# A change to a kernel

A Trainium2 kernel in Tile. Each change is traced through the code before it is run; then its result is given, and at the end why.

## The inputs

From the reference program:

~~~python
D_MODEL = 1024
BATCH = 1
SEQ = 512
DEPTH = 2
D_FF = 2816
EPS = 1e-6
N_EVEN = (DEPTH + 1) // 2
N_ODD = DEPTH // 2
GLA_HEADS = 4
GLA_VAL = D_MODEL // 2
GLA_DV = GLA_VAL // GLA_HEADS
GLA_DK = GLA_DV // 2
GLA_KEY = GLA_HEADS * GLA_DK
GLA_GATE_RANK = 16
GLA_TAU = 16.0
GLA_CHUNK = 64
POOL_WINDOWS = (2, 4, 8, 16)
POOL_GROUPS = 4
POOL_WIDTH = D_MODEL // 2
POOL_GDIM = POOL_WIDTH // POOL_GROUPS
IN0_WIDTH = 2 * GLA_KEY + 2 * GLA_VAL + GLA_GATE_RANK + POOL_WIDTH
NSA_HDIM = 64
NSA_HEADS = D_MODEL // NSA_HDIM
NSA_KV_GROUPS = 2
NSA_HPG = NSA_HEADS // NSA_KV_GROUPS
NSA_KV = NSA_KV_GROUPS * NSA_HDIM
CMP_BLOCK = 32
CMP_STRIDE = 16
CMP_HIDDEN = 256
SLC_BLOCK = 64
SLC_TOP = 16
WINDOW = 512
Q_BLOCK = 128
IN1_WIDTH = NSA_HEADS * NSA_HDIM + 6 * NSA_KV + 3 * NSA_HEADS
NEG = -1e30
FORCE = 1e4
kernel_name = "hybrid_gla_pool_nsa_macaron"
_first_inputs = setup_inputs
~~~

The reference program's inputs, by name, type and shape:

~~~text
x: float32 [1, 512, 1024]
norm_ffn1: float32 [2, 1024]
ffn1_wg: float32 [2, 1024, 2816]
ffn1_wu: float32 [2, 1024, 2816]
ffn1_wd: float32 [2, 2816, 1024]
norm_mix: float32 [2, 1024]
norm_ffn2: float32 [2, 1024]
ffn2_wg: float32 [2, 1024, 2816]
ffn2_wu: float32 [2, 1024, 2816]
ffn2_wd: float32 [2, 2816, 1024]
a_w_in: float32 [1, 1024, 2064]
a_gate_w2: float32 [1, 16, 256]
a_gate_b: float32 [1, 256]
a_gla_norm: float32 [1, 128]
a_pool_w: float32 [1, 4, 128, 128]
a_pool_scale: float32 [1, 512]
a_w_out: float32 [1, 1024, 1024]
c_w_in: float32 [1, 1024, 1840]
c_cmp_pe: float32 [1, 32, 64]
c_cmpk_w1: float32 [1, 2048, 256]
c_cmpk_w2: float32 [1, 256, 64]
c_cmpv_w1: float32 [1, 2048, 256]
c_cmpv_w2: float32 [1, 256, 64]
c_w_out: float32 [1, 1024, 1024]
final_norm: float32 [1024]
~~~

## The kernel

This version passes the check below. Parts that the changes do not touch are left out, as marked.

~~~python
from contextlib import ExitStack
import concourse.bass as bass
import concourse.tile as tile
from concourse import mybir
F32 = mybir.dt.float32
F32R = mybir.dt.float32r
BF = mybir.dt.bfloat16
U32 = mybir.dt.uint32
AF = mybir.ActivationFunctionType
OP = mybir.AluOpType
AX = mybir.AxisListType
PSUM = bass.MemoryType.PSUM
T = 512
# ... lines 14 to 36 stand in the diff
        out.append(((nm,), 1024, True))
    for i in range(4):
        out.append((("v", i), 1024, True))
    for i in (3, 2, 1, 0):
        out.append((("p", i), 1024, True))
    for i in range(4):
        out.append((("gg", i), 1024, True))
# ... lines 44 to 47 left out
    for nm in ("kc", "vc"):
# ... lines 49 to 65 left out
def _build(ctx, tc, nc, a, stages):
    if stages is None:
        stages = ("f0", "m0", "f1", "f2", "m1", "f3", "fin")
    pool = lambda name, bufs=1, **kw: tc.tile_pool(name=name, bufs=bufs, **kw)
    cst = ctx.enter_context(pool("cst"))
    res = ctx.enter_context(pool("res"))
    xp = ctx.enter_context(pool("xp", 8))
    wp = ctx.enter_context(pool("wp", 3))
    npl = ctx.enter_context(pool("npl", 1))
    ctx.enter_context(tc.manual_schedule())
    V, S, P, TE = nc.vector, nc.scalar, nc.gpsimd, nc.tensor
# ... lines 77 to 81 left out
    vec = cst.tile([128, -(-N_VEC // 64) * 64], F32, name="vec")
    ident = cst.tile([128, 128], F32, name="ident")
# ... lines 84 to 86 left out
    zero = cst.tile([128, 64], F32, name="zero")
    V.memset(zero, 0.0)
    V.memset(mhalf, -0.5)
    ones_r = cst.tile([128, 128], F32R, name="ones_r")
    V.tensor_copy(ones_r, ones)
    warm = cst.tile([1, 64], F32, name="warm")[:, 0:1]
    S.activation(warm, ones[0:1, 0:1], AF.Silu)
    units = [u for u in unit_shapes()]
    def used(key):
        if key[0] in ("g", "u", "d"):
            return f"f{key[1]}" in stages
        if key[0] in ("kc", "vc", "ks", "kw", "vsw", "w1", "qq", "co"):
            return "m1" in stages
        return "m0" in stages
    offs, off = [], 0
    for key, n, sp in units:
        offs.append(off)
        off += 128 * n
    sel = [i for i, (key, n, sp) in enumerate(units) if used(key)]
    class Stream:
        def __init__(self):
            self.i = self.nd = self.ncv = 0
            self.pool_lo = False
            self.raw, self.hi, self.lo = {}, {}, {}
        def dma_parts(self, parts):
            key, n, sp = units[sel[0]]
            t = wp.tile([128, 1024], F32, name="wr", bufs=NRAW)
            src = bass.AP(tensor=a["wts"].tensor, offset=a["wts"].offset + offs[sel[0]], ap=[[n, 128], [1, n]])
            self.raw[0] = t
            self.nd = 1
            for c in range(parts):
                c = slice(n * c // parts, n * (c + 1) // parts)
                nc.sync.dma_start(t[:, c], src[:, c])
                yield
        def dma(self, upto):
            while self.nd < min(upto, len(sel)):
                j = self.nd
                if j >= NRAW:
# ... lines 125 to 161 stand in the diff
                self.half(512)
        def next(self, *key):
            j = self.i
            assert units[sel[j]][0] == key, (units[sel[j]][0], key)
            self.i += 1
            self.dma(j + 1)
            self.conv(j + 1)
            return self.hi.pop(j, None), self.lo.pop(j, None), self.raw.pop(j)
        def pump(self, ahead=2):
            self.dma(self.i + ahead)
            self.conv(self.i + ahead)
            self.dma(self.i + 5)
    W = Stream()
    class Norm:
        def __init__(self, gi):
            self.gi = gi
# ... lines 178 to 190 stand in the diff
            else:
                sq = npl.tile([128, T], F32, name="sq", bufs=2)
                S.activation(sq, h[k], AF.Square)
                eng.tensor_tensor(self.ssum, self.ssum, sq, op=OP.add)
            self.n += 1
        def add(self, k):
            self.split(k)
            self.square(k)
        def add_final(self, k, c):
            g = vec[:, self.gi * 8 + k:self.gi * 8 + k + 1]
            if k < KB - 1:
                self.square(k)
                S.activation(h[k], h[k], AF.Copy, scale=g)
                return
            if c.start == 0:
                self.last = npl.tile([128, T], F32, name="sq", bufs=2)
                self.hg = npl.tile([128, T], F32, name="rstd")
            S.activation(self.last[:, c], h[k][:, c], AF.Square)
            if c.stop == T:
                V.tensor_scalar(self.hg, h[k], g, None, op0=OP.mult)
        def finish1(self, ps):
            self.rcol = rms_cols(self.ssum, 1.0 / D, ps)
            self.dg = rms_diag(self.rcol)
# ... lines 214 to 233 stand in the diff
    def rms_rows(dg, ps, pool_, name, bufs):
        TE.matmul(ps, ones_r, dg[0], start=True, stop=False)
        TE.matmul(ps, ones_r, dg[1], start=False, stop=True)
        t = pool_.tile([128, T], F32, name=name, bufs=bufs)
        S.activation(t, ps, AF.Copy)
        return t
    def mm3(out, wh, wl, xh, xl, first, last):
        TE.matmul(out, wh, xh, start=first, stop=False)
        TE.matmul(out, wh, xl, start=False, stop=False)
        TE.matmul(out, wl, xh, start=False, stop=last)
    def proj(out, w, nm, ncol=128, mid=None):
        hi, lo, _ = w
        for k in range(KB):
            if k == 6 and mid:
# ... lines 248 to 322 stand in the diff
            early = c.enter_context(ExitStack())
            se = early.enter_context(pool("m0e", 1, reuse_waits="tile"))
            ps = c.enter_context(pool("m0p", 2, space=PSUM, reuse_waits="tile"))
            cmask = sb.tile([128, 128], F32, name="cmask")
            nc.sync.dma_start(cmask, a["gmask"])
            gw2 = sb.tile([48, 256], F32, name="gw2")
# ... lines 329 to 332 left out
            P.memset(smask, 1.0)
            P.memset(smask[:, 0:T:64], 0.0)
            attT = []
            for i in range(4):
                t = sb.tile([128, T], F32, name=f"attT{i}")
                P.memset(t, 0.0)
                attT.append(t)
            def pj():
                return ps.tile([128, T], F32, name="pj", bufs=2)
            def at():
                return ps.tile([128, T], F32, name="at", bufs=2)
            pgr = ps.tile([128, T], F32, name="po", bufs=3)
            ghl = W.next("gr")[0]
            for k in range(KB):
                TE.matmul(pgr[0:48, :], ghl[:, k * 48:(k + 1) * 48], nm.xh[k], start=k == 0, stop=False,
                          skip_group_check=True)
                TE.matmul(pgr[0:16, :], ghl[:, k * 48:k * 48 + 16], nm.xl[k], start=False, stop=k == KB - 1,
                          skip_group_check=True)
            W.pump()
            nm.finish1(at())
            pk0 = pj()
            proj(pk0, W.next("k0"), nm)
            rstd = nm.finish2(at())
            rcol = nm.rcol
            grT = se.tile([48, T], F32, name="grT")
            V.tensor_mul(grT, pgr[0:48, :], rstd[0:48, :])
            kT, qT = [], []
            def evac(name, p, scale=None):
                t = se.tile([128, T], F32, name=name)
                if scale is None:
                    V.tensor_mul(t, p, rstd)
                else:
                    V.scalar_tensor_tensor(t, p, scale, rstd, op0=OP.mult, op1=OP.mult)
                return t
            kT.append(evac("kT0", pk0))
            W.pump()
            pk1 = pj()
            proj(pk1, W.next("k1"), nm)
            kT.append(evac("kT1", pk1))
            W.pump()
            bT, kend, qdec, kinv, dec = [], [], [], [], []
            zz = []
            for b in range(2):
                pz = at()
                TE.matmul(pz, gw2[:, b * 128:(b + 1) * 128], grT, start=True, stop=True)
                z = sb.tile([128, T], F32, name="w", bufs=5)
                S.activation(z, pz, AF.Identity, bias=vec[:, C_GATEB + b:C_GATEB + b + 1])
                na = sb.tile([128, T], F32, name="w", bufs=5)
                V.scalar_tensor_tensor(na, z, -1.0, z, op0=OP.mult, op1=OP.min)
                S.activation(na, na, AF.Exp)
                zz.append((z, na))
            for b in range(2):
                z, na = zz[b]
                S.activation(na, na, AF.Ln, bias=one_c[:, 0:1])
                V.scalar_tensor_tensor(z, z, 0.0, na, op0=OP.min, op1=OP.subtract)
# ... lines 388 to 398 left out
            for b in range(2):
# ... lines 400 to 403 left out
                e2 = sb.tile([128, T], F32, name="w", bufs=5)
# ... lines 405 to 432 left out
            for i in range(4):
                hi, lo, _ = W.next("v", i)
# ... lines 435 to 459 left out
            sl = c.enter_context(pool("m0l", 1, reuse_waits="tile"))
# ... lines 461 to 469 left out
            sg = {}
            def gproj(i):
# ... lines 472 to 475 left out
                sg[i] = sl.tile([128, T], F32, name="sg", bufs=2)
# ... lines 477 to 480 left out
            def pproj(i):
# ... lines 482 to 485 left out
                src, step = x, 1
                for q in range(i + 1):
                    dst = wsum[2 + i % 2] if q == i else wsum[q % 2]
                    P.tensor_tensor(dst[:, 16:], src[:, 16:], src[:, 16 - step:16 - step + T], op=OP.add)
                    src, step = dst, step * 2
                win[i] = (x, src)
                W.pump()
            def pmean(i):
                x, src = win[i]
                t = sb.tile([128, T], F32, name="w", bufs=5)
                V.scalar_tensor_tensor(t, src[:, 16:], 1.0 / (2 << i), x[:, 16:], op0=OP.mult, op1=OP.subtract)
                t2 = sb.tile([128, 64], F32, name="pd2", bufs=2)[:, 0:16]
# ... lines 498 to 500 left out
                pl = sl.tile([128, T], F32R, name="pl")
# ... lines 502 to 553 left out
                r_ = rms_rows(og[hd][3], ps.tile([128, T], F32, name="pn", bufs=1), sb, "w", 5)
# ... lines 555 to 601 left out
            def out(d, pd, w, ks_):
                hi, lo, _ = w
                for k in ks_:
                    mm3(pd, hi[:, k * 128:(k + 1) * 128], lo[:, k * 128:(k + 1) * 128], mh[k], ml[k], k == 7, k == 3)
# ... lines 606 to 621 left out
    def mixer1(nm, nxt):
        with ExitStack() as c:
            sb = c.enter_context(pool("m1s", 1, reuse_waits="tile"))
# ... lines 625 to 645 left out
            op_ = c.enter_context(pool("m1o", 1, reuse_waits="tile"))
            o = [op_.tile([128, T], F32, name=f"o{m}") for m in range(KB)]
            aq = c.enter_context(pool("m1u", 1, reuse_waits="tile"))
# ... lines 649 to 687 left out
            def values(tb, part, bank=None):
                if part == 0:
                    pvs[tb] = bank or ps.tile([128, T], F32, name="O", bufs=2)
                p = pvs[tb]
                hi, lo, _ = vsw[part]
                for k in range(VPART[part], VPART[part + 1]):
                    c = slice((k - VPART[part]) * 304, (k - VPART[part] + 1) * 304)
                    xh, xl = nm.xh[k][:, tb * 128:(tb + 1) * 128], nm.xl[k][:, tb * 128:(tb + 1) * 128]
                    mm3(p[:, 0:304], xh, xl, hi[:, c], lo[:, c], k == 0, k == KB - 1)
# ... lines 697 to 706 left out
            with ExitStack() as c2:
                s2 = c2.enter_context(pool("m1t", 1, reuse_waits="tile"))
                ps = c2.enter_context(pool("m1p", 2, space=PSUM, reuse_waits="tile"))
# ... lines 710 to 715 left out
                    return ps.tile([128, T], F32, name="pn", bufs=2)
# ... lines 717 to 779 left out
                    u = aq.tile([62, 256], F32, name="gu", bufs=2)
# ... lines 781 to 825 left out
                pk = ps.tile([128, T], F32, name="T", bufs=2)
# ... lines 827 to 860 left out
            ps = c.enter_context(pool("m1q", 1, space=PSUM, reuse_waits="tile"))
            att_ = c.enter_context(ExitStack())
            at_ = att_.enter_context(pool("m1a", 1, reuse_waits="tile"))
# ... lines 864 to 870 left out
                bk = ps.tile([128, T], F32, name="S", bufs=3)
# ... lines 872 to 890 left out
                    St[u] = at_.tile([128, 64], F32, name="st", bufs=3)[:, 0:16]
                    Pt[u] = at_.tile([128, 1280], F32, name="P", bufs=3)
# ... lines 893 to 910 left out
                bk = ps.tile([128, T], F32, name="T", bufs=2)
# ... lines 912 to 951 left out
                    p = ps.tile([128, T], F32, name="S", bufs=3)
# ... lines 953 to 974 left out
                    p = ps.tile([128, T], F32, name="S", bufs=3)
# ... lines 976 to 1079 left out
            sp = c.enter_context(pool("m1x", 1, reuse_waits="tile"))
# ... lines 1081 to 1094 left out
    first = W.dma_parts(4)
# ... lines 1096 to 1103 left out
    nm = Norm(gains[stages[0]])
# ... lines 1105 to 1112 left out
    for i, s in enumerate(stages):
        if s == "fin":
            with ExitStack() as c:
                ps = c.enter_context(pool("zp", 8, space=PSUM, reuse_waits="tile"))
                ob_ = c.enter_context(pool("zo", 1, reuse_waits="tile"))
# ... lines 1118 to 1120 left out
                def sums(x, first):
                    for tb in range(4):
                        TE.matmul(p[:, tb:tb + 1], x[:, tb * 128:(tb + 1) * 128], ones[:, 0:1],
                                  start=first and tb == 0, stop=not first, skip_group_check=True)
# ... lines 1125 to 1135 left out
                var = npl.tile([128, 64], F32, name="var", bufs=2)[:, 0:4]
                V.tensor_scalar(var, p[:, 0:4], 1.0 / D, EPS, op0=OP.mult, op1=OP.add)
                rc = npl.tile([128, 64], F32, name="rc", bufs=2)[:, 0:4]
# ... lines 1139 to 1153 left out
        last = i == len(stages) - 1
        nxt = Norm(gains[stages[i + 1]] if not last else 0)
        sp = last or stages[i + 1] != "fin"
# ... lines 1157 to 1162 left out
        nm = nxt
# ... lines 1164 to 1169 left out
    A = lambda n: np.asarray(i[n])
# ... lines 1171 to 1175 left out
    fs = [sum(PARTS[:p]) for p in range(len(PARTS))]
    wout, cout = A("a_w_out")[0], A("c_w_out")[0]
    w1 = [A("c_cmpk_w1")[0], A("c_cmpv_w1")[0]]
    for key, n, sp in unit_shapes():
# ... lines 1180 to 1189 left out
        elif t in ("q0", "q1", "k0", "k1"):
# ... lines 1191 to 1201 left out
        elif t in ("kc", "vc", "ks", "kw"):
# ... lines 1203 to 1216 left out
    wts = np.concatenate(parts)
# ... lines 1218 to 1224 left out
    rc = np.stack([f(1) / np.minimum(np.arange(16) + 1, 2 << g).astype(f) for g in range(4)]).reshape(1, 64)
    vec = np.concatenate(
        [col(A("norm_ffn1")[0]), col(A("norm_ffn1")[1]), col(A("norm_mix")[0]), col(A("norm_mix")[1]),
         col(A("norm_ffn2")[0]), col(A("norm_ffn2")[1]), col(A("final_norm")),
         col(A("a_gate_b")[0]), col(A("a_gla_norm")[0]), col(A("a_pool_scale")[0]), vany, rowm, pe, w2[0], w2[1],
         np.repeat(rc, 128, 0)], axis=1).astype(f)
# ... lines 1231 to 1237 left out
        hi = (b & np.uint32(0xFFFFF000)).view(f)
# ... lines 1239 to 1241 left out
        hi, lo = split(-slopes[n] * t.astype(f))
        sh, sl = split(np.full(T, slopes[n], f))
# ... lines 1244 to 1274 left out
~~~

## The check

Each version is built for the chip and then run in the instruction-level simulator with its race detector on. The run must end, and the outputs must be finite and agree with the reference within bounds. A version can fail by a data race, a semaphore race, a deadlock, NaN or inf, wrong values, a read of memory that it has not written, or a refusal by the build. The simulator fills memory that was never written with NaN and refuses most reads of bytes that still belong to an earlier tile. Tile gives a tile its slot at its first write; tiles of one tag take their slots in the order in which the code first writes them, while other ready work may be reordered; a deadlock over slots is found when the kernel is built. The race detector takes semaphore waits and drains, with what follows from them, as order. Queue order serves between TensorE's matmuls and transposes, except in the row-tile case below; on another engine it does not order a compute instruction's write after an earlier compute instruction's read, whatever the distance. It also counts as data races, when nothing orders them, two engines on one PSUM bank and 32-partition quadrant, reads included; two matmuls from different row tiles of one tiling mode into one bank and quadrant; and two Pool instructions in which different Q7 cores both read or both write the same 16 partitions, the cores being counted from each operand's start partition. A wait on an engine's compute instruction covers its earlier compute instructions. Most reads of SBUF or PSUM bytes last written under another tensor's name are refused, padding included.

## Change 1, to the kernel above

~~~diff
--- before.py
+++ after.py
@@ -14,23 +14,38 @@
 D = 1024
 F = 2816
 KB = D // 128
-PARTS = (8, 7, 7)
+PARTS = (4, 4, 4, 4, 6)
+PLAIN = 2
+DORD = (0, 4, 1, 5, 2, 6, 3, 7)
 EPS = 1e-6
 C_GATEB, C_GLAN, C_POOLS, C_VANY, C_ROWM, C_PE, C_W2, C_RC = 56, 58, 59, 63, 64, 66, 82, 338
 N_VEC = 402
 NRAW = 3
 VPART = (0, 3, 6, 8)
+def half_step():
+    ev = [(t, 2 * q + e) for q in range(PLAIN) for t in "gu" for e in range(2)]
+    m0, end = 2 * PLAIN, len(PARTS) - 1
+    d = [("d", p, i, 0, PARTS[p]) for p in range(end) for i in DORD]
+    for m in range(m0, 22):
+        x, y = (d.pop(0) if d and m > m0 else None for _ in range(2))
+        if m == m0:
+            ev += [(n, m) for n in (1, 2, 5, 6)]
+        else:
+            ev += [e for e in ((1, m), (2, m), (7, m - 1), (5, m), x, (6, m), (3, m - 1), (4, m - 1), y) if e]
+    ev += [(7, 21), (3, 21), (4, 21)] + [("d", end, i, 0, 4) for i in DORD[:2]]
+    return ev + [("d", end, i, 4 * (n < 2), PARTS[end]) for n, i in enumerate(DORD)]
 def unit_shapes():
     out = []
     def ffn(j):
-        f0 = 0
-        for p, n in enumerate(PARTS):
-            for f in range(f0, f0 + n):
-                out.append((("g", j, f), 1024, True))
-                out.append((("u", j, f), 1024, True))
-            for d in range(KB):
-                out.append((("d", j, p, d), n * 128, True))
-            f0 += n
+        for e in half_step():
+            if e[0] in ("g", "u"):
+                out.append(((e[0], j, e[1]), 1024, True))
+            elif e[0] == 1:
+                q, t = divmod(e[1], 2)
+                for f in (2 * q, 2 * q + 1):
+                    out.append((("gu"[t], j, f), 1024, True))
+            elif e[0] == "d" and e[3] == 0:
+                out.append((("d", j, e[1], e[2]), PARTS[e[1]] * 128, True))
     ffn(0)
     out.append((("gr",), 128, True))
     for nm in ("k0", "k1", "q0", "q1"):
@@ -125,37 +140,46 @@
                     o = j - NRAW
                     if o >= (self.ncv if units[sel[o]][2] else self.i):
                         return
-                key, n, sp = units[sel[j]]
-                t = wp.tile([128, 1024], F32, name="wr", bufs=NRAW)
-                src = bass.AP(tensor=a["wts"].tensor, offset=a["wts"].offset + offs[sel[j]],
-                              ap=[[n, 128], [1, n]])
-                nc.sync.dma_start(t[:, :n], src)
-                self.raw[j] = t
+                self.fetch(j, wp.tile([128, 1024], F32, name="wr", bufs=NRAW))
                 self.nd += 1
+        def fetch(self, j, t):
+            key, n, sp = units[sel[j]]
+            src = bass.AP(tensor=a["wts"].tensor, offset=a["wts"].offset + offs[sel[j]], ap=[[n, 128], [1, n]])
+            nc.sync.dma_start(t[:, :n], src)
+            self.raw[j] = t
         def half(self, c0, w=512):
             j = self.ncv
             if j >= len(sel):
                 return
-            key, n, sp = units[sel[j]]
             if c0 + w >= 1024:
                 self.ncv += 1
-            if sp and c0 < n:
-                if c0 == 0:
-                    self.hi[j] = wp.tile([128, 1024], F32R, name="wh")
-                    self.lo[j] = wp.tile([128, 1024], F32R, name="wl")
-                hi, lo, c = self.hi[j], self.lo[j], slice(c0, min(c0 + w, n))
-                if key[0] == "gr":
-                    q = hi[:, 0:384].rearrange("p (a b) -> p a b", b=48)
-                    r = self.raw[j][:, 0:128].rearrange("p (a b) -> p a b", b=16)
-                    S.activation(q[:, :, 0:16], r, AF.Copy)
-                    S.activation(q[:, :, 16:32], zero[:, None, 0:16].to_broadcast([128, 8, 16]), AF.Copy)
-                    V.tensor_sub(q[:, :, 32:48], r, f32(q[:, :, 0:16]))
-                    return
+            if units[sel[j]][2] and c0 < units[sel[j]][1]:
+                self.half_hi(j, c0, w)
+                self.half_lo(j, c0, w)
+        def half_hi(self, j, c0, w=512):
+            key, n, sp = units[sel[j]]
+            if j not in self.hi:
+                self.hi[j] = wp.tile([128, 1024], F32R, name="wh")
+                self.lo[j] = wp.tile([128, 1024], F32R, name="wl")
+            hi, c = self.hi[j], slice(c0, min(c0 + w, n))
+            if key[0] == "gr":
+                q = hi[:, 0:384].rearrange("p (a b) -> p a b", b=48)
+                r = self.raw[j][:, 0:128].rearrange("p (a b) -> p a b", b=16)
+                S.activation(q[:, :, 0:16], r, AF.Copy)
+                S.activation(q[:, :, 16:32], zero[:, None, 0:16].to_broadcast([128, 8, 16]), AF.Copy)
+            else:
                 S.activation(hi[:, c], self.raw[j][:, c], AF.Copy)
-                if self.pool_lo:
-                    P.tensor_tensor(lo[:, c], self.raw[j][:, c], f32(hi[:, c]), op=OP.subtract)
-                else:
-                    V.tensor_sub(lo[:, c], self.raw[j][:, c], f32(hi[:, c]))
+        def half_lo(self, j, c0, w=512):
+            key, n, sp = units[sel[j]]
+            hi, lo, c = self.hi[j], self.lo[j], slice(c0, min(c0 + w, n))
+            if key[0] == "gr":
+                q = hi[:, 0:384].rearrange("p (a b) -> p a b", b=48)
+                r = self.raw[j][:, 0:128].rearrange("p (a b) -> p a b", b=16)
+                V.tensor_sub(q[:, :, 32:48], r, f32(q[:, :, 0:16]))
+            elif self.pool_lo:
+                P.tensor_tensor(lo[:, c], self.raw[j][:, c], f32(hi[:, c]), op=OP.subtract)
+            else:
+                V.tensor_sub(lo[:, c], self.raw[j][:, c], f32(hi[:, c]))
         def conv(self, upto):
             while self.ncv < min(upto, len(sel)):
                 self.half(0)
@@ -178,13 +202,17 @@
             self.xh, self.xl = [None] * KB, [None] * KB
             self.ssum = npl.tile([128, T], F32, name="ssum")
             self.n = 0
+        def gain(self, k):
+            return vec[:, self.gi * 8 + k:self.gi * 8 + k + 1]
+        def split_hi(self, k):
+            self.xh[k] = xp.tile([128, T], F32R, name="xh")
+            self.xl[k] = xp.tile([128, T], F32R, name="xl")
+            S.activation(self.xh[k], h[k], AF.Copy, scale=self.gain(k))
+        def split_lo(self, k):
+            V.scalar_tensor_tensor(self.xl[k], h[k], self.gain(k), f32(self.xh[k]), op0=OP.mult, op1=OP.subtract)
         def split(self, k):
-            g = vec[:, self.gi * 8 + k:self.gi * 8 + k + 1]
-            xh = xp.tile([128, T], F32R, name="xh")
-            xl = xp.tile([128, T], F32R, name="xl")
-            S.activation(xh, h[k], AF.Copy, scale=g)
-            V.scalar_tensor_tensor(xl, h[k], g, f32(xh), op0=OP.mult, op1=OP.subtract)
-            self.xh[k], self.xl[k] = xh, xl
+            self.split_hi(k)
+            self.split_lo(k)
         def square(self, k, eng=P):
             if self.n == 0:
                 S.activation(self.ssum, h[k], AF.Square)
@@ -214,20 +242,28 @@
         def finish2(self, ps):
             self.rstd = rms_rows(self.dg, ps, npl, "rstd", 1)
             return self.rstd
-    def rms_cols(ssum, scale, ps):
+    def rms_mm(ssum, ps):
         for i in range(4):
             TE.matmul(ps[:, i:i + 1], ssum[:, i * 128:(i + 1) * 128], ones[:, 0:1], start=True, stop=True)
+    def rms_var(scale, ps):
         var = npl.tile([128, 64], F32, name="var", bufs=2)[:, 0:4]
         V.tensor_scalar(var, ps[:, 0:4], scale, EPS, op0=OP.mult, op1=OP.add)
+        return var
+    def rms_pow(var):
         rc = npl.tile([128, 64], F32, name="rc", bufs=2)[:, 0:4]
         P.tensor_tensor(rc, var, mhalf, op=OP.pow)
         return rc
+    def rms_cols(ssum, scale, ps):
+        rms_mm(ssum, ps)
+        return rms_pow(rms_var(scale, ps))
+    def rms_blocks(dg, rc):
+        for i in range(4):
+            V.tensor_scalar(dg[:, i * 128:(i + 1) * 128], ident, rc[:, i:i + 1], None, op0=OP.mult)
     def rms_diag(rc):
         hi = npl.tile([128, T], F32R, name="dgh")
         lo = npl.tile([128, T], F32R, name="dgl")
         dg = npl.tile([128, T], F32, name="sq", bufs=2)
-        for i in range(4):
-            V.tensor_scalar(dg[:, i * 128:(i + 1) * 128], ident, rc[:, i:i + 1], None, op0=OP.mult)
+        rms_blocks(dg, rc)
         S.activation(hi, dg, AF.Copy)
         V.tensor_sub(lo, dg, f32(hi))
         return hi, lo
@@ -248,75 +284,419 @@
                 mid()
             mm3(out, hi[:, k * ncol:(k + 1) * ncol], lo[:, k * ncol:(k + 1) * ncol],
                 nm.xh[k], nm.xl[k], k == 0, k == KB - 1)
+    class Step:
+        def __init__(self, eng, cost, fn, deps, lock):
+            self.eng, self.cost, self.fn, self.lock = eng, cost, fn, lock
+            self.deps = [d for d in deps if d is not None]
+            self.next, self.due = [], None
+    class Buf:
+        def __init__(self, ring, tile_=None):
+            self.ring, self.tile_, self.touch = ring, tile_, []
+            ring.uses.append(self)
+        @property
+        def t(self):
+            if self.tile_ is None:
+                self.tile_ = self.ring.new()
+            return self.tile_
+    class Ring:
+        def __init__(self, n, new):
+            self.n, self.new, self.uses = n, new, []
+    class Plan:
+        HOP = 60
+        def __init__(self):
+            self.steps, self.rings = [], []
+        def ring(self, n, new):
+            self.rings.append(Ring(n, new))
+            return self.rings[-1]
+        def add(self, eng, cost, fn, deps=(), bufs=(), lock=False):
+            s = Step(eng, cost, fn, deps, lock)
+            for b in bufs:
+                b.touch.append(s)
+            self.steps.append(s)
+            return s
+        def order(self):
+            steps = self.steps
+            for r in self.rings:
+                u = [b for b in r.uses if b.touch]
+                for b in u:
+                    for s in b.touch[1:]:
+                        if s is not b.touch[0]:
+                            s.deps.append(b.touch[0])
+                for i in range(1, len(u)):
+                    f = u[i].touch[0]
+                    f.deps += [x for x in [u[i - 1].touch[0]] + (u[i - r.n].touch if i >= r.n else []) if x is not f]
+            for i, s in enumerate(steps):
+                s.n, s.deps = i, list(dict.fromkeys(s.deps))
+                for d in s.deps:
+                    d.next.append(s)
+            at = 0
+            for s in steps:
+                if s.eng == "PE":
+                    s.due = at
+                    at += s.cost
+            open_ = {s: len(s.next) for s in steps}
+            todo = [s for s in steps if not s.next]
+            while todo:
+                s = todo.pop()
+                if s.due is None:
+                    s.due = min([n.due - self.HOP for n in s.next] + [at]) - s.cost
+                for d in s.deps:
+                    open_[d] -= 1
+                    if not open_[d]:
+                        todo.append(d)
+            wait = {s: len(s.deps) for s in steps}
+            ready = {s: 0 for s in steps}
+            free = {"PE": 0, "SP": 0, "DVE": 2000, "ACT": 1500, "POOL": 1500}
+            line = {e: [s for s in steps if s.eng == e] for e in free}
+            can = {e: [s for s in line[e] if not wait[s]] for e in ("DVE", "ACT", "POOL")}
+            held = {"DVE": 0, "POOL": 0}
+            out = []
+            while len(out) < len(steps):
+                best = None
+                for e in free:
+                    if e in ("PE", "SP"):
+                        if not line[e] or wait[line[e][0]]:
+                            continue
+                        s = line[e][0]
+                        k = (max(free[e], ready[s]), -1e12)
+                    else:
+                        if not can[e]:
+                            continue
+                        other = held["POOL"] if e == "DVE" else held["DVE"] if e == "POOL" else 0
+                        begin = lambda s: max(free[e], ready[s], other if s.lock or e == "POOL" else 0)
+                        first_ = min(begin(s) for s in can[e])
+                        s = min((s for s in can[e] if max(free[e], ready[s]) <= first_ + 30), key=lambda s: (s.due, s.n))
+                        k = (begin(s), s.due)
+                    if best is None or k < best[0]:
+                        best = (k, s, e)
+                (t, _), s, e = best
+                (can if e in can else line)[e].remove(s)
+                end = t + s.cost
+                free[e] = t + 1900 if e == "SP" else end
+                if s.lock or e == "POOL":
+                    held[e] = end
+                out.append((t, s))
+                for n in s.next:
+                    wait[n] -= 1
+                    ready[n] = max(ready[n], end + (self.HOP if n.eng != e else 0))
+                    if not wait[n] and n.eng in can:
+                        can[n.eng].append(n)
+            return [s for t, s in sorted(out, key=lambda x: (x[0], x[1].n))]
+        def run(self):
+            for s in self.order():
+                s.fn()
     def ffn(j, nm, nxt, split=True, first=False):
         with ExitStack() as c:
-            ap_ = c.enter_context(pool(f"fa{j}", 12, reuse_waits="tile"))
+            ap_ = c.enter_context(pool(f"fa{j}", 6, reuse_waits="tile"))
             wk = c.enter_context(pool(f"fw{j}", 2, reuse_waits="tile"))
-            ps = c.enter_context(pool(f"fp{j}", 2, space=PSUM, reuse_waits="tile"))
-            f0 = 0
-            for p, n in enumerate(PARTS):
-                ah, al = [], []
-                wait = []
-                def gate(pg):
-                    t1 = wk.tile([128, T], F32, name="t1")
-                    V.tensor_mul(t1, pg, nm.rstd)
-                    sg = wk.tile([128, T], F32, name="sg")
-                    S.activation(sg, t1, AF.Silu)
-                    return sg
-                def act(pu, sg):
-                    t2 = wk.tile([128, T], F32, name="t2")
-                    V.tensor_mul(t2, pu, nm.rstd)
-                    av = wk.tile([128, T], F32, name="av")
-                    V.tensor_mul(av, sg, t2)
-                    ahi = ap_.tile([128, T], F32R, name="ahi")
-                    alo = ap_.tile([128, T], F32R, name="alo")
-                    S.activation(ahi, av, AF.Copy)
-                    V.tensor_sub(alo, av, f32(ahi))
-                    ah.append(ahi)
-                    al.append(alo)
-                def norm(step):
-                    pn = ps.tile([128, T], F32, name="pn", bufs=1)
-                    if step:
-                        nm.finish2(pn)
+            fs = c.enter_context(pool(f"fs{j}", 1, reuse_waits="tile"))
+            ps = c.enter_context(pool(f"fp{j}", 3, space=PSUM, reuse_waits="tile"))
+            pl = Plan()
+            A, B = slice(0, 256), slice(256, T)
+            H0, H1 = slice(0, T), slice(T, 2 * T)
+            pe = lambda cost, fn, deps=(), bufs=(): pl.add("PE", cost, fn, deps, bufs)
+            act = lambda n, fn, deps=(), bufs=(): pl.add("ACT", 100 + n, fn, deps, bufs)
+            dve = lambda n, fn, deps=(), bufs=(), lock=False: pl.add("DVE", 155 + n, fn, deps, bufs, lock)
+            gps = lambda fn, deps=(), bufs=(): pl.add("POOL", 1300, fn, deps, bufs)
+            def ring(n, p, name, dt=F32, w=T, count=1):
+                def new():
+                    t = [p.tile([128, w], dt, name=name + "hl"[i] * (count > 1), bufs=n) for i in range(count)]
+                    return t if count > 1 else t[0]
+                return pl.ring(n, new)
+            def pair_ring(n, p, a_, b_, w):
+                return pl.ring(n, lambda: (p.tile([128, w], F32R, name=a_, bufs=n), p.tile([128, w], F32R, name=b_, bufs=n)))
+            Rw = {"wr": ring(NRAW, wp, "wr", w=1024), "wf": ring(1, fs, "wf", w=1024), "wg": ring(2, fs, "wg", w=1024)}
+            Rh = pair_ring(3, wp, "wh", "wl", 1024)
+            Rt = {n: ring(2 if n == "T4" else 1, fs, n) for n in ("T1", "T2", "T3", "T4")}
+            Rs = pair_ring(4, fs, "sh", "sl", T)
+            Rx = ring(4, fs, "xs", F32R, 1536)
+            RU, Rcg, Rcu = ring(2, wk, "U"), ring(4, wk, "cg"), ring(2, wk, "cu")
+            Ra = pair_ring(6, ap_, "ahi", "alo", T)
+            Rxy, Rz, Rpd = ring(3, ps, "xy"), ring(3, ps, "z"), ring(2, ps, "pd")
+            Rq = ring(2, npl, "sq")
+            at = W.i
+            raw, con = {}, {}
+            def load(tag):
+                nonlocal at
+                u = at
+                at += 1
+                if u < W.nd:
+                    assert tag == "wr"
+                    raw[u] = (Buf(Rw[tag], W.raw.get(u)), None)
+                else:
+                    b = Buf(Rw[tag])
+                    raw[u] = (b, pl.add("SP", 3500, lambda: W.fetch(u, b.t), (), (b,)))
+                return u
+            def convert(u):
+                b, ld = raw[u]
+                key, n, sp = units[sel[u]]
+                w = Buf(Rh, (W.hi[u], W.lo[u]) if u < W.ncv else None)
+                ends = []
+                for c in (slice(0, min(n, T)), slice(T, n)):
+                    if c.start >= n:
+                        continue
+                    if u < W.ncv:
+                        ends.append(None)
+                        continue
+                    def hi(c=c):
+                        S.activation(w.t[0][:, c], b.t[:, c], AF.Copy)
+                    def lo(c=c):
+                        V.tensor_sub(w.t[1][:, c], b.t[:, c], f32(w.t[0][:, c]))
+                    m = c.stop - c.start
+                    s = act(m, hi, (ld,), (w, b))
+                    ends.append(dve(m, lo, (s,), (w, b), True))
+                con[u] = (w, ends)
+            st = {}
+            def norm_cols(dep):
+                b, q = Buf(Rpd), Buf(Rq)
+                s = pe(600, lambda: rms_mm(nm.ssum, b.t), (dep,), (b,))
+                s = dve(0, lambda: st.__setitem__("var", rms_var(1.0 / D, b.t)), (s,), (b,))
+                s = gps(lambda: nm.__dict__.__setitem__("rcol", rms_pow(st["var"])), (s,))
+                s = dve(500, lambda: rms_blocks(q.t, nm.rcol), (s,), (q,))
+                def hi():
+                    st["dg"] = (npl.tile([128, T], F32R, name="dgh"), npl.tile([128, T], F32R, name="dgl"))
+                    S.activation(st["dg"][0], q.t, AF.Copy)
+                s1 = act(T, hi, (s,), (q,))
+                s2 = dve(T, lambda: V.tensor_sub(st["dg"][1], q.t, f32(st["dg"][0])), (s1,), (q,), True)
+                st["dgs"] = (s1, s2)
+            def norm_rows():
+                b = Buf(Rpd)
+                def mm():
+                    TE.matmul(b.t, ones_r, st["dg"][0], start=True, stop=False)
+                    TE.matmul(b.t, ones_r, st["dg"][1], start=False, stop=True)
+                s = pe(500, mm, st["dgs"], (b,))
+                def copy():
+                    nm.rstd = npl.tile([128, T], F32, name="rstd")
+                    S.activation(nm.rstd, b.t, AF.Copy)
+                return act(T, copy, (s,), (b,))
+            whole, sg, ah = {}, {}, {}
+            rstd = None
+            def mul(out, x, y, n=T, lock=False):
+                return n, (lambda: V.tensor_mul(out(), x(), y())), lock
+            def plain(t, f):
+                u = load("wr")
+                convert(u)
+                w, ends = con[u]
+                p = Buf(Rz if f % 2 else Rxy)
+                def mm(ks_):
+                    for k in ks_:
+                        mm3(p.t, w.t[0][:, k * 128:(k + 1) * 128], w.t[1][:, k * 128:(k + 1) * 128],
+                            nm.xh[k], nm.xl[k], k == 0, k == KB - 1)
+                pe(2724, lambda: mm(range(4)), (ends[0],), (w, p))
+                whole[t, f] = (p, pe(2724, lambda: mm(range(4, 8)), (ends[1],), (w, p)))
+                return whole[t, f][1]
+            def finish(q, e, c, deps, s):
+                sb_, sdep = s
+                x = dve(T, lambda: V.tensor_mul(c.t, c.t, sb_.t), tuple(deps) + (sdep,), (c, sb_), True)
+                a_ = Buf(Ra)
+                x1 = act(T, lambda: S.activation(a_.t[0], c.t, AF.Copy), (x,), (c, a_))
+                x2 = dve(T, lambda: V.tensor_sub(a_.t[1], c.t, f32(a_.t[0])), (x1,), (c, a_), True)
+                ah[2 * q + e] = (a_, x2)
+            def plain_out(t, f):
+                p, s = whole.pop((t, f))
+                c = Buf(Rcg if t == "g" else Rcu)
+                s = dve(T, lambda: V.tensor_mul(c.t, p.t, nm.rstd), (s, rstd), (p, c))
+                if t == "g":
+                    sg[f] = (c, act(T, lambda: S.activation(c.t, c.t, AF.Silu), (s,), (c,)))
+                else:
+                    finish(f // 2, f % 2, c, (s,), sg.pop(f))
+            xsum, xdif = {}, []
+            def x_sums(k):
+                g0, g1 = nm.gain(k), nm.gain(k + 4)
+                q, t, s = Buf(Rq), Buf(RU), Buf(Rx)
+                s1 = act(256, lambda: S.activation(q.t[:, A], h[k + 4][:, B], AF.Copy, scale=g1), (), (q,))
+                s1 = dve(325, lambda: V.scalar_tensor_tensor(t.t[:, A], h[k][:, B], g0, q.t[:, A], op0=OP.mult, op1=OP.add),
+                         (s1,), (q, t), True)
+                s2 = dve(325, lambda: V.scalar_tensor_tensor(t.t[:, B], h[k][:, A], g0, t.t[:, A], op0=OP.mult,
+                                                             op1=OP.subtract), (s1,), (t,), True)
+                s3 = dve(325, lambda: V.scalar_tensor_tensor(q.t[:, B], h[k + 4][:, A], g1, t.t[:, B], op0=OP.mult,
+                                                             op1=OP.add), (s2,), (q, t), True)
+                s2 = act(T, lambda: S.activation(s.t[:, 0:T], t.t, AF.Copy), (s2,), (t, s))
+                s3 = act(256, lambda: S.activation(s.t[:, T:768], q.t[:, B], AF.Copy), (s3,), (q, s))
+                s2 = dve(T, lambda: V.tensor_sub(s.t[:, 768:768 + T], t.t, f32(s.t[:, 0:T])), (s2,), (t, s), True)
+                s3 = dve(256, lambda: V.tensor_sub(s.t[:, 768 + T:1536], q.t[:, B], f32(s.t[:, T:768])), (s3,), (q, s), True)
+                xsum[k] = (s, s2, s3)
+            def x_dif(k, dep):
+                g, q = nm.gain(k), Buf(Rq)
+                s = dve(256, lambda: V.tensor_sub(q.t[:, A], h[k][:, A], h[k][:, B]), (), (q,), True)
+                s = act(256, lambda: S.activation(nm.xh[k][:, B], q.t[:, A], AF.Copy, scale=g), (s, dep), (q,))
+                xdif.append(dve(325, lambda: V.scalar_tensor_tensor(
+                    nm.xl[k][:, B], q.t[:, A], g, f32(nm.xh[k][:, B]), op0=OP.mult, op1=OP.subtract), (s,), (q,), True))
+            pair = {}
+            uses = {5: "T1", 6: "T2", 7: "T3", 3: "B22", 4: "T4"}
+            def sums(m, r0, r1):
+                (b0, l0), (b1, l1) = r0, r1
+                t = {n: Buf(Rt[n]) for n in ("T1", "T2", "T4", "T3")}
+                def sub(o, x, y, op=OP.subtract):
+                    return lambda: P.tensor_tensor(o.t, x(), y(), op=op)
+                s1 = gps(sub(t["T1"], lambda: b1.t[:, H0], lambda: b0.t[:, H0]), (l0, l1), (t["T1"], b0, b1))
+                s2 = gps(sub(t["T2"], lambda: t["T1"].t, lambda: b1.t[:, H1]), (s1, l1), (t["T2"], t["T1"], b1))
+                s4 = gps(sub(t["T4"], lambda: b0.t[:, H1], lambda: t["T2"].t, OP.add), (s2, l0), (t["T4"], t["T2"], b0))
+                s3 = gps(sub(t["T3"], lambda: b1.t[:, H1], lambda: b1.t[:, H0]), (l1,), (t["T3"], b1))
+                s = {"T1": s1, "T2": s2, "T3": s3, "T4": s4}
+                return {n: (t[n], s[n]) for n in t}
+            def operand(n, m):
+                name = uses[n]
+                if name == "B22":
+                    b, dep = pair[m]["r1"]
+                    src = lambda: b.t[:, H1]
+                else:
+                    b, dep = pair[m]["t"][name]
+                    src = lambda: b.t
+                w = Buf(Rs)
+                s = act(T, lambda: S.activation(w.t[0], src(), AF.Copy), (dep,), (w, b))
+                return w, dve(T, lambda: V.tensor_sub(w.t[1], src(), f32(w.t[0])), (s,), (w, b), True)
+            def product(n, m):
+                u = m % 2
+                if n == 1:
+                    u0, u1 = load("wf" if u else "wr"), load("wg")
+                    convert(u0)
+                    pair[m] = {"w": con[u0], "r1": raw[u1], "t": sums(m, raw[u0], raw[u1]), "xy": Buf(Rxy)}
+                p = pair[m]
+                if n == 5:
+                    p["z"] = Buf(Rz)
+                xy, z = p["xy"], p.get("z")
+                if n in (1, 2):
+                    w, dep = p["w"][0], [p["w"][1][n - 1]]
+                    ws = lambda: [x[:, (n - 1) * T:n * T] for x in w.t]
+                else:
+                    w, dep = operand(n, m)
+                    dep, ws = [dep], lambda: w.t
+                dep += {5: [x[1] for x in xsum.values()], 3: [x[2] for x in xsum.values()], 7: xdif}.get(n, [])
+                dep += [p[x] for x in {6: ("e2", "e2c"), 7: ("e6",), 4: ("e7",), 3: ("e7c",)}.get(n, ())]
+                acc = z if n in (5, 3) else xy
+                def mm():
+                    o, q, r = {1: (0, A, 0), 2: (4, A, 0), 7: (0, B, 0), 4: (4, B, 0), 5: (0, slice(0, 256), 1),
+                               6: (0, slice(256, 512), 1), 3: (0, slice(512, 768), 1)}[n]
+                    out, (hi, lo) = acc.t[:, B if n == 2 else A], ws()
+                    for k in range(4):
+                        if r:
+                            s = xsum[k][0].t
+                            xh, xl = s[:, 0:768], s[:, 768:1536]
+                        else:
+                            xh, xl = nm.xh[k + o], nm.xl[k + o]
+                        wh, wl = hi[:, k * 128:(k + 1) * 128], lo[:, k * 128:(k + 1) * 128]
+                        start = k == 0 and n in (1, 5)
+                        TE.matmul(out, wh, xh[:, q], start=start, stop=False, skip_group_check=True)
+                        TE.matmul(out, wh, xl[:, q], start=False, stop=False, skip_group_check=True)
+                        TE.matmul(out, wl, xh[:, q], start=False, stop=k == 3, skip_group_check=True)
+                done = p[n] = pe(1440, mm, dep, (w, acc))
+                if n == 2:
+                    U = p["U"] = Buf(RU)
+                    p["c"] = c0, c1 = [Buf(Rcu if u else Rcg) for _ in range(2)]
+                    p["e2"] = act(256, lambda: S.activation(U.t[:, B], xy.t[:, A], AF.Copy), (done,), (xy, U))
+                    p["e2c"] = dve(256, lambda: V.tensor_add(c0.t[:, A], xy.t[:, B], U.t[:, B]), (p["e2"],), (xy, U, c0))
+                    return
+                if n in (1, 5):
+                    return
+                U, (c0, c1) = p["U"], p["c"]
+                if n == 6:
+                    p["e6"] = act(256, lambda: S.activation(U.t[:, A], xy.t[:, A], AF.Copy), (done,), (xy, U))
+                elif n == 7:
+                    p["e7"] = act(256, lambda: S.activation(U.t[:, B], xy.t[:, A], AF.Copy), (done, p["e2c"]), (xy, U))
+                    p["e7c"] = dve(256, lambda: V.tensor_add(c1.t[:, B], z.t[:, A], U.t[:, B]), (p["e7"], p[5]), (z, U, c1))
+                elif n == 3:
+                    p["e3"] = dve(256, lambda: V.tensor_add(c1.t[:, A], z.t[:, A], U.t[:, A]), (done, p["e6"]), (z, U, c1))
+                else:
+                    x1 = dve(256, lambda: V.tensor_mul(c0.t[:, A], c0.t[:, A], nm.rstd[:, A]), (p["e2c"], rstd), (c0,), True)
+                    y = dve(T, lambda: V.tensor_mul(c1.t, c1.t, nm.rstd), (p["e3"], p["e7c"], rstd), (c1,), True)
+                    x2 = dve(256, lambda: V.tensor_mul(c0.t[:, B], xy.t[:, A], nm.rstd[:, B]), (done, rstd), (xy, c0))
+                    if not u:
+                        sg[m] = [(c0, act(T, lambda: S.activation(c0.t, c0.t, AF.Silu), (x1, x2), (c0,))),
+                                 (c1, act(T, lambda: S.activation(c1.t, c1.t, AF.Silu), (y,), (c1,)))]
                     else:
-                        nm.finish1(pn)
-                f1 = 1 if first else 0
-                for f in range(f0, f0 + n):
-                    pg = ps.tile([128, T], F32, name="pg")
-                    proj(pg, W.next("g", j, f), nm)
-                    if f == f1:
-                        norm(0)
-                    W.pump()
-                    sg = gate(pg) if f > f1 else None
-                    pu = ps.tile([128, T], F32, name="pu")
-                    proj(pu, W.next("u", j, f), nm, mid=(lambda: norm(1)) if f == f1 else None)
-                    wait.append((pg, pu, sg))
-                    if f < f1:
-                        W.pump()
-                        for k in range(4, KB):
-                            nm.square(k, V)
-                        continue
-                    for n_, (g_, u_, s_) in enumerate(wait):
-                        s_ = s_ or gate(g_)
-                        if n_ == 0:
-                            W.pump()
-                        act(u_, s_)
-                    wait = []
-                f0 += n
-                for d in range(KB):
-                    pd = ps.tile([128, T], F32, name="pd")
-                    hi, lo, _ = W.next("d", j, p, d)
-                    for k in range(n):
-                        mm3(pd, hi[:, k * 128:(k + 1) * 128], lo[:, k * 128:(k + 1) * 128],
-                            ah[k], al[k], k == 0, k == n - 1)
-                    fin = p == len(PARTS) - 1 and not split
-                    for c in ((slice(0, 256), slice(256, T)) if fin and d == KB - 1 else (slice(0, T),)):
-                        V.scalar_tensor_tensor(h[d][:, c], pd[:, c], 0.5, h[d][:, c], op0=OP.mult, op1=OP.add)
-                        if fin:
-                            nxt.add_final(d, c)
-                    if p == len(PARTS) - 1 and split:
-                        nxt.add(d)
-                    W.pump()
+                        s = sg.pop(m - 1)
+                        finish(m // 2, 0, c0, (x1, x2), s[0])
+                        finish(m // 2, 1, c1, (y,), s[1])
+            pds = {}
+            last = len(PARTS) - 1
+            def down(p, d, k0, k1):
+                f0, n = sum(PARTS[:p]), PARTS[p]
+                if k0 == 0:
+                    u = load("wr")
+                    convert(u)
+                    pds[d] = (Buf(Rpd), con[u])
+                b, (w, ends) = pds[d]
+                def mm():
+                    for k in range(k0, k1):
+                        mm3(b.t, w.t[0][:, k * 128:(k + 1) * 128], w.t[1][:, k * 128:(k + 1) * 128], ah[f0 + k][0].t[0],
+                            ah[f0 + k][0].t[1], k == 0, k == n - 1)
+                s = pe(681 * (k1 - k0), mm, [*ends] + [ah[f0 + k][1] for k in range(k0, k1)],
+                       [w, b] + [ah[f0 + k][0] for k in range(k0, k1)])
+                if k1 < n:
+                    return
+                end, fin = p == last, p == last and not split
+                def out(c):
+                    return lambda: V.scalar_tensor_tensor(h[d][:, c], b.t[:, c], 0.5, h[d][:, c], op0=OP.mult, op1=OP.add)
+                if fin and d == KB - 1:
+                    for c in (A, B):
+                        s1 = dve(256, out(c), (s,), (b,))
+                        act(256, lambda c=c: nxt.add_final(d, c), (s1,))
+                    return
+                s = dve(T, out(slice(0, T)), (s,), (b,))
+                if not end:
+                    return
+                if not fin:
+                    s1 = act(T, lambda: nxt.split_hi(d), (s,))
+                    dve(T + 60, lambda: nxt.split_lo(d), (s1,), (), True)
+                square(nxt, d, s)
+                if fin:
+                    act(T, lambda: S.activation(h[d], h[d], AF.Copy, scale=nxt.gain(d)), (s,))
+            sums_of = {}
+            def square(x, k, dep, eng=None):
+                dep = (dep, sums_of.get(x))
+                if x.n + sums_of.get((x, "n"), 0) == 0:
+                    sums_of[x] = act(T, lambda: S.activation(x.ssum, h[k], AF.Square), dep)
+                else:
+                    q = Buf(Rq)
+                    s = act(T, lambda: S.activation(q.t, h[k], AF.Square), dep[:1], (q,))
+                    fn = lambda: (eng or P).tensor_tensor(x.ssum, x.ssum, q.t, op=OP.add)
+                    sums_of[x] = dve(T, fn, (s, dep[1]), (q,), True) if eng else gps(fn, (s, dep[1]), (q,))
+                sums_of[x, "n"] = sums_of.get((x, "n"), 0) + 1
+            np_, todo = 0, []
+            if first:
+                for k in range(4, KB):
+                    square(nm, k, None, V)
+            for e in half_step():
+                if e[0] == "d":
+                    down(*e[1:])
+                elif e[0] not in ("g", "u"):
+                    product(*e)
+                else:
+                    done = plain(*e)
+                    np_ += 1
+                    todo.append(e)
+                    if np_ == 2 + first:
+                        norm_cols(sums_of.get(nm))
+                    elif np_ == 3 + first:
+                        rstd = norm_rows()
+                    if np_ <= 4:
+                        x_sums(np_ - 1)
+                    if rstd:
+                        for x in todo:
+                            plain_out(*x)
+                        todo = []
+                    if np_ == 4 * PLAIN:
+                        for k in range(4):
+                            x_dif(k, done)
+            end = at
+            for u in range(end, min(end + NRAW, len(sel))):
+                load("wr")
+            for u in range(end, min(end + 2, len(sel))):
+                w = Buf(Rh)
+                for c0 in (0, T):
+                    if c0 < units[sel[u]][1]:
+                        b, ld = raw[u]
+                        def hi(u=u, c0=c0, w=w):
+                            W.hi[u], W.lo[u] = w.t
+                            W.half_hi(u, c0)
+                        s = act(T, hi, (ld,), (b, w))
+                        dve(T, lambda u=u, c0=c0: W.half_lo(u, c0), (s,), (b, w), True)
+            pl.run()
+            for d in (W.raw, W.hi, W.lo):
+                for u in [u for u in d if u < end]:
+                    del d[u]
+            W.i, W.nd, W.ncv = end, at, min(end + 2, len(sel))
     def mixer0(nm, nxt):
         with ExitStack() as c:
             sb = c.enter_context(pool("m0s", 1, reuse_waits="tile"))
~~~

### Trace

1. Hunks in order.
 - Constants: `PARTS` (8,7,7) becomes (4,4,4,4,6); `half_step()` lists events; `unit_shapes` orders the weight units from it.
 - Stream: `fetch`, `half_hi`, `half_lo` are split out; tags wr, wh, wl.
 - Norm and rms helpers are split into parts; tags xh, xl, var, rc, sq, dgh, dgl.
 - `ffn` is rebuilt on `Plan`, `Ring`, `Buf`: the first 4 feature blocks plain, the other 18 by seven products per 2x2 block. New tags wf, wg, T1..T4, sh/sl, xs, U, cg, cu; PSUM tags xy(3), z(3), pd(2).

2. Does event order match unit order? `half_step` gives g0,g1,u0,u1,g2,g3,u2,u3, then m=4..21. Event (1,4) gives q=2, t=0: g4,g5; (1,5) gives u4,u5; (1,21) gives u20,u21. `product` loads u0 then u1 at n==1 only, and `down` loads only when `k0 == 0`, as `unit_shapes` tests `e[3] == 0`. There are 32 early d events against 17*2=34 places, so all fit. The last part's d0 and d4 run k 0..4, then 4..6, and the other six run whole. Orders agree.

3. Are activations ready for each down? d0 (m=5) needs f0..3, plain. d8 (m=9) needs f4..7; u6,u7 finish at (4,7) in trip 8. d16 (m=13) needs f11, finished in trip 12. d24 (m=17) needs f15, finished in trip 16. Part 4's first halves need f19, from trip 20; the second halves follow (4,21). Good.

4. Algebra. Let a,b,c,d = b0.H0, b0.H1, b1.H0, b1.H1 and x,y,v,w = X11,X12,X21,X22. T1=c-a, T2=c-a-d, T4=b+c-a-d, T3=d-c. `x_sums` yields y+w, then x-y-w, then v+x-y-w; `x_dif` puts x-y over X12.
 - c0.A = P1+P2 = ax+bv: right.
 - c1.B = P5+P1+P6+P7. Coefficient of x: a+(c-a-d)+(d-c)=0; of y: (c-a)-(c-a-d)-(d-c)=c; of w: (c-a)-(c-a-d)=d. So cy+dw: right.
 - c1.A = P5+P3+P1+P6: x gives c, y gives 0, w gives 0, v gives d: right.
 - c0.B = P1+P6+P7+P4: x 0, y a, w b: right.

5. PSUM bits. Product 1 starts with `start = k == 0 and n in (1, 5)` on xy[:,A]; the Trainium skill's PSUM page says this clears bits over the whole bank. Product 2 into columns B then finds clear bits and overwrites. Products 6, 7, 4 add into A; 5 starts z and 3 adds. No second start lands in an open bank. This closes.

6. Can a partial sum be overwritten before it is read? xy: `6: ("e2", "e2c")`, `7: ("e6",)`, `4: ("e7",)`; z: `3: ("e7c",)`. U[:,B] is written by e2, read by e2c, rewritten by e7 under `(done, p["e2c"])`. ScalarE e2 and VectorE e2c both read xy, but e2c depends on e2; matmuls wait for both, and Tile serialises one bank between engines. No collision remains.

7. Does `x_dif` destroy X12 too soon? Its ScalarE write depends on `done`, the last plain matmul group, and earlier ones precede it on PE. Later products reading xh[0..3] use A, except 7, which wants the difference and depends on `xdif`. h[0] is first changed by d0, on PE after (7,4) and (5,5), so h is still original for x_dif and for the sums feeding 5. The third sum reads h[4..7]; d4 is y of trip 5, after (3,4), which waits for it. Closed.

8. Ring cycles: could `order()` find no ready step? Most ring dependencies point to earlier-added steps. One points forward: `Ra` has 6 slots, f6 wants f0's slot, last read by d7, which is y of trip 8, after (4,7). The ScalarE step x1 waits for that PE step, and d7 does not depend on f6; d8 in trip 9 does. The same shape recurs at f10/d15, f14/d23, f18/d31; no loop. Rcu's c is held until x2; next needed by (2,9), after d7. cg needs 4: pair m finishes in trip m+2, reused at m+4. U 2, xy 3, z 3, wg 2 (read by operand 3 one trip later), wf 1 per odd m, all reach.

9. Preloaded units: `Buf(Rw[tag], W.raw.get(u))` takes the old tile; those already converted have no touches and drop out, so they do not hold ring slots in the plan. Up to 3 are preloaded, all plain, so `assert tag == "wr"` holds. At the end three loads and two conversions are added, and W.i, W.nd, W.ncv agree with end, at, end+2. For "gr", n=128, so only c0=0 is converted, as `half` does. The hi half is written before V reads it, through the step dependency.

10. Final half-step without split: `square(nxt, d, s)` reads h[d], and `S.activation(h[d], h[d], ..., scale=nxt.gain(d))` overwrites it with dependency (s,) only. Can the overwrite be emitted first? Both become ready when s ends unless the square waits for its sq slot. Two sq slots; successive downs cost 4086, so d-2's Pool add (1300) is long finished; d0 uses ssum, and d4, 1362 later, finds slots idle since `x_dif`. With both ready, the key is `(s.due, s.n)`: the copy has no follower, due = at-612; the square is followed by a Pool add due by at-1300, so it is earlier. The square goes first. A fragile spot, but the numbers settle it.

11. Slot of nxt.xh: 8 xp slots, all held by nm's tiles until (4,21); the first `split_hi` follows a later PE step. rstd's one slot: `hg` comes after the last rstd reader. ssum likewise.

12. Space in bytes. ffn: ahi/alo 24576; U, cg, cu 16384; wf+wg 12288; T1..T4 10240; sh/sl 16384; xs 24576: 104448. Outside: xp 32768, wp 36864, npl 13312, h 16384 if eight tiles, cst about 4352: 103680. Total 208128 against about 208 KiB, slack about 4,700. Lines 77 to 81 and 84 to 86 are left out, so some of this is inferred. PSUM: 3+3+2 = 8 banks, exactly full.

13. Operand rules. Pool steps read only SBUF; each VectorE step takes at most one PSUM input (xy with U, z with U, pd with h). Matmul operands are written as F32R by ScalarE or VectorE. d widths 512 and 768 fit; `convert` skips the second slice when n is 512, leaving one entry in ends. Closures bind per call or by default arguments. `Buf.t` makes tiles in emission order and live ones never exceed the ring.

14. Weighing. No certain fault stands. Remaining exposure: the SBUF total with unseen lines, and the unguarded square before scale. The riskiest new access is the rewrite of xh[k][:,B], closed by `(s, dep)` in `x_dif` and by `7: xdif`. Rounding grows a little through the sums, but hi and lo halves are kept. The forecast is that the version builds and agrees with the reference.

Verdict before the run: it passes the check (chance of passing: 80 in 100).

### Result

The version passed the check.

## Why change 1 passed

A near version deadlocked:

~~~text
DeadlockException: Deadlock detected!
Tile wr_3677 (needed by I-3678, InstDMACopy from kernel.py::148) is waiting for a slot of tag 'wr' (without tag= or offset=, a tile's tag is its name) of pool 'wp' (bufs=3); all of that tag's slots are held by wr_3475, wr_3520, wr_3560.
Tile wh_3602 (needed by I-3604, InstActivation from kernel.py::438) is waiting for a slot of tag 'wh' (without tag= or offset=, a tile's tag is its name) of pool 'wp' (bufs=3); all of that tag's slots are held by wh_3477, wh_3522, wh_3562.
If the tiles on a line above must be live at the same time, raise bufs= for their tag or give some of them another tag.
  line 1646, in kernel: with tile.TileContext(nc) as tc:
~~~

From that version to this one:

~~~diff
--- before.py
+++ after.py
@@ -319,4 +319,8 @@
             for r in self.rings:
                 u = [b for b in r.uses if b.touch]
+                for b in u:
+                    for s in b.touch[1:]:
+                        if s is not b.touch[0]:
+                            s.deps.append(b.touch[0])
                 for i in range(1, len(u)):
                     f = u[i].touch[0]
~~~

The easiest break is a ring tile that takes its slot at a step other than its buffer's first. `Buf.t` makes the tile when any step first touches it, but the ring rule in `order()` makes only `u[i].touch[0]` wait for all touches of the buffer `r.n` places back.

In `convert`, a wide unit's wh buffer has two `hi` steps, and each depends directly only on the load `ld`. Without the added lines, once the load is done and the first half is held back by the ring, the second half is free on ACT. Emitted then, it makes the wh tile while three older ones are live, and ACT stands at that write.

The near version lacked the lines ending in `s.deps.append(b.touch[0])`. Its message fits: `wh_3602`, needed by an InstActivation, waits while `wh_3477`, `wh_3522` and `wh_3562` hold all three slots, and the DMA for `wr_3677` waits for a wr slot. That I-3604 is a second-half `hi` is likely; the message does not say which half.

The added lines tie every later touch to the first, so no step makes the tile before the ring lets it. The limit of three slots comes from the message; the ordering rule comes from the code. Tile found that deadlock at build, so no program existed.

On a chip. No chip run of this version is shown, and a pass in the simulator leaves that open.

The trace in hindsight. The forecast was right, but the deciding guard was never named. Step 8 checked what the ring rule makes first touches wait for, and step 13 asserted "live ones never exceed the ring" without asking whether a later touch could be emitted first.

Step 8 is false in "One points forward: `Ra`". T3 does too: its ring has one slot, and `sums` at (1,m) must wait for `operand(7, m-1)`, added later in that trip. That operand does not need the new T3, so no loop follows.

Step 9's "Up to 3 are preloaded" is too low. The line `self.dma(self.i + 5)` in `pump` can leave five, two of them converted. The first eight units are all plain, so the assert still holds.

Step 11's "all held by nm's tiles until (4,21)" is false for `xh[0..3]`, whose last reader is (7,21). The conclusion about the first `split_hi` is unaffected.

Step 13's "Matmul operands are written as F32R by ScalarE or VectorE" is false for `rms_mm`, which takes `nm.ssum`, an F32 tile into which Pool adds by default.

Step 12 rested partly on left-out constants; the pass settles that the space fits. Step 10's doubt is settled to the extent that the emitted order gave values within bounds.

To carry over. When a planner makes tiles lazily at whichever step runs first, check that every step touching a buffer, a second-half conversion included, is ordered after the one step that carries the slot-release dependencies.
